# A change to a kernel

A Trainium2 kernel in raw Bass. Each change is traced through the code before it is run; then its result is given, and at the end why.

## The inputs

From the reference program:

~~~python
D_MODEL = 1024
BATCH = 1
SEQ = 512
DEPTH = 2
GRID_W = 64
CTX_LEN = 256
N_MIXERS = 2
EPS = 1e-6
NA_HEADS = 16
NA_HEAD_DIM = D_MODEL // NA_HEADS
WIN_H = 8
WIN_W = 16
HG_HEADS = 8
HG_EXPAND = 128
HG_FDIM = HG_HEADS * HG_EXPAND
HG_HEAD_V = D_MODEL // HG_HEADS
CHUNK = 64
D_FF = -(-(8 * D_MODEL) // (3 * 256)) * 256
N_NA_LAYERS = (DEPTH + 1) // 2
N_HG_LAYERS = DEPTH // 2
ATT_PATTERNS = ((128, 1), (512, 4), (2048, 16))
N_ATT_GROUPS = 3
ATT_HEADS_PER_GROUP = 4
ATT_HEAD_DIM = 128
ATT_QKV = N_ATT_GROUPS * ATT_HEADS_PER_GROUP * ATT_HEAD_DIM
ATT_OUT = ATT_HEADS_PER_GROUP * ATT_HEAD_DIM
ATT_BLOCK = 128
RET_HEADS = 4
RET_QK_DIM = D_MODEL // RET_HEADS
RET_V_DIM = D_MODEL // RET_HEADS
RET_QK = RET_HEADS * RET_QK_DIM
RET_WIDTH = RET_HEADS * RET_V_DIM
RET_CHUNK = 128
ROPE_BASE = 10000.0
NEG_INF = -1e30
SPLIT_SIZES = (ATT_QKV, ATT_QKV, ATT_QKV, ATT_OUT, RET_QK, RET_QK, RET_WIDTH, RET_WIDTH, D_MODEL, D_MODEL)
IN_WIDTH = sum(SPLIT_SIZES)
def setup_inputs(seed=0):
    out = dict(first_inputs(seed))
    for name, value in second_inputs(seed + 1).items():
        if name != "x":
            out[name + "_2"] = value
    return out
def setup_inputs(seed=0):
    import zlib
    import numpy as np
    out = dict(_drawn_inputs(seed))
    spreads = {}
    factors = {'norm1_g': 5.918,
     'norm2_g': 2.892,
     'na_q_gain': 8.0,
     'na_k_gain': 8.0,
     'na_rpb': 6.495,
     'hg_lower': 4.837,
     'hg_norm_g': 7.287,
     'norm_w_2': 8.0,
     'b_ada_2': 8.0,
     'ret_gn_w_2': 27.793,
     'final_norm_w_2': 33.733}
    for name, (base, spread) in spreads.items():
        noise = np.random.default_rng([zlib.crc32(name.encode()), seed]).standard_normal(out[name].shape)
        drawn = base * np.exp(spread * noise) if base else spread * noise
        out[name] = jnp.asarray(drawn.astype(out[name].dtype))
    for name, factor in factors.items():
        out[name] = (out[name] * factor).astype(out[name].dtype)
    return out
~~~

## The kernel

This version passes the check below. Parts that the changes do not touch are left out, as marked.

~~~python
from contextlib import ExitStack
import numpy as np
import concourse.bass as bass
from concourse import mybir
F32 = mybir.dt.float32
F32R = mybir.dt.float32r
I32 = mybir.dt.int32
U32 = mybir.dt.uint32
U8 = mybir.dt.uint8
ALU = mybir.AluOpType
ACT = mybir.ActivationFunctionType
AX_X = mybir.AxisListType.X
P = 128
D = 1024
KC = D // P
LAT, CTX = 512, 256
TOK = LAT + CTX
GRID_W = 64
ROWS = LAT // GRID_W
# ... lines 20 to 28 left out
PANEL_W = 48
RPB_PAD = 63
WIN0 = [0, 8, 24, 32]
SCAN = 128
NCH = LAT // SCAN
LEVELS = [64, 32, 16, 8, 4, 2, 1]
# ... lines 35 to 58 left out
class Schedule:
# ... lines 60 to 70 left out
    def ev(self, *stage):
        self.plan.append(stage)
# ... lines 73 to 81 left out
        for _ in range(count):
# ... lines 83 to 117 left out
        for _ in range(count):
# ... lines 119 to 148 left out
    def interleave(self, producers, mixers, chunks, tail=(), tail_chunks=0):
        for i, pieces in enumerate(producers):
            beside = tail_chunks if tail and i == len(producers) - 1 else chunks
            for j, p in enumerate(pieces):
                last = j == len(pieces) - 1
                p(then=(lambda i=i, beside=beside: self.start_background(*mixers[i], beside)) if last else None)
        if tail:
            for p in tail:
                p()
            self.end_background()
            return
        self.flush()
        self.end_background()
# ... lines 162 to 171 left out
    def na_mixer(self, i):
        self.ev("na_in", i)
        yield
        for g in range(3):
            self.ev("na_vt", i, g)
            yield
        for j in range(2):
            self.ev("na_sum", i, j)
            yield
            self.ev("na_nrm", i, j)
# ... lines 182 to 197 stand in the diff
        yield
        yield
# ... lines 200 to 208 left out
        jobs = [(d, li) for d in range(2) for li in range(len(LEVELS))]
        for s in range(len(jobs) + LAG):
            if s >= LAG:
                self.ev("hg_a", i, *jobs[s - LAG])
            if s < len(jobs):
                self.ev("hg_df", i, *jobs[s])
            if 1 <= s <= len(jobs):
                self.ev("hg_fa", i, *jobs[s - 1])
# ... lines 217 to 292 left out
    def na_pieces(self, i):
        return [lambda then, c=c, name=name: self.piece(self.io["qkv"][c * KC + i], KC, "hc", (name, i), then=then,
                                                        gate=("norm", 0) if i == 0 and c == 0 else None)
                for c, name in enumerate(("na_q", "na_k", "na_v"))]
# ... lines 297 to 319 left out
    def main(self):
# ... lines 321 to 323 left out
            self.feed(0, k)
            self.flush_late()
# ... lines 326 to 332 stand in the diff
        for m in range(KC):
            self.piece(io["na_o"][m], KC, "hc", ("res", m, 0, 2, 1), gate=("to_h", 0) if m == 0 else None)
# ... lines 335 to 342 left out
        self.interleave([self.hg_pieces(i) for i in range(HG_HEADS)], [(self.hg_mixer(i), 36) for i in range(HG_HEADS)], 5 * (KC - 1))
# ... lines 344 to 385 left out
def build(nc, io):
    ctx = ExitStack()
    with ctx:
# ... lines 389 to 395 left out
        IDENT, ONE_D, ONE_128, ONE_256, ONE_64B = (cm[:, i, :] for i in range(5))
# ... lines 397 to 399 left out
        RS = sb("rstd", [P, TOK])
# ... lines 401 to 415 left out
        with ExitStack() as st:
            OL, OC = sb("o_lat", [P, KC, LAT], F32, st), sb("o_ctx", [P, KC, CTX], F32, st)
            na_q, na_k = (ring(n, 2, [P, TOK], st) for n in ("na_q", "na_k"))
            na_v = ring("na_v", 2, [P, 10 * P], st)
            na_vt = ring("na_vt", 2, [P, 10, P], st)
            na_panel = ring("na_panel", 2, [P, ROWS, PANEL_W], st)
            na_bias = ring("na_bias", 2, [P, ROWS, 32], st)
            na_p = ring("na_p", 3, [P, 512], st)
            na_pt = ring("na_pt", 3, [P, 4, P], st)
            na_stat = ring("na_stat", 4, [P, 8], st)
            na_mask = sb("na_mask", [P, 4, 32], F32, st)
# ... lines 427 to 449 left out
        COS, SIN = sb("cos", [P, LAT]), sb("sin", [P, LAT])
# ... lines 451 to 477 left out
                YRh, YRl = sb("yr_high", [P, KC, LAT], F32R, st), sb("yr_low", [P, KC, LAT], F32R, st)
                Mh, Ml = sb("m_high", [P, KC, LAT], F32R, st), sb("m_low", [P, KC, LAT], F32R, st)
# ... lines 480 to 486 stand in the diff
        plan, pieces = sch.plan, sch.pieces
        nth, seen = {}, {}
        for ev in plan:
# ... lines 490 to 503 left out
        s_dve, s_pool = sem("s_dve_chain"), sem("s_pool_chain")
# ... lines 505 to 508 left out
        for ev in plan:
# ... lines 510 to 531 left out
        for ev in plan:
# ... lines 533 to 541 left out
        for ev in plan:
# ... lines 543 to 557 left out
        for ev in plan:
# ... lines 559 to 563 left out
        s_nmask, s_panel = sem("s_na_mask"), [sem("s_panel0"), sem("s_panel1")]
        s_qg, s_nsq, s_nvt, s_nvtc = sem("s_q_gain"), sem("s_na_square"), sem("s_na_vt_bank"), sem("s_na_vt")
        s_nsum, s_nln, s_nrs, s_nn = sem("s_na_sum"), sem("s_na_ln"), sem("s_na_rstd"), sem("s_na_normed")
        s_nbias, s_nsc, s_nadd, s_nmax = sem("s_na_bias"), sem("s_na_score"), sem("s_na_biased"), sem("s_na_max")
        s_nexp, s_np, s_ntu, s_npt = sem("s_na_exp"), sem("s_na_p"), sem("s_na_turn"), sem("s_na_pt")
        s_nva, s_no = sem("s_na_value"), sem("s_na_o")
# ... lines 570 to 590 left out
        def mix_uses(ev):
# ... lines 592 to 601 left out
            if kind == "na_sum":
                return [(s_nln, 2 * v - 1), (s_nln, 2 * v)]
# ... lines 604 to 612 stand in the diff
                return [(s_hvtc, v)]
            if kind == "hg_kt":
# ... lines 615 to 642 left out
        mix_bank, mix_before, frees = {}, {}, []
        for ev in plan:
# ... lines 645 to 650 left out
        for ev in plan:
# ... lines 652 to 680 left out
        for ev in plan:
# ... lines 682 to 687 left out
        NL = len(LEVELS)
        block = ctx.enter_context(nc.Block())
        @block.sync
        def _(e):
# ... lines 692 to 708 left out
            for ev in plan:
                kind = ev[0]
                if kind == "w":
                    n, p = ev[1], pieces[ev[1]]
                    slot, use = raw_use[ev]
                    free_raw(ev)
                    e.dma_start(raw[slot][:, 0:p.kn * P], p.src).then_inc(s_raw[slot], 16)
                elif kind == "ada":
                    _, layer, idx, k = ev
                    slot, use = raw_use[ev]
# ... lines 719 to 723 left out
                    e.dma_start(raw[slot][:, :], src).then_inc(s_raw[slot], 16)
                elif kind == "shift":
                    _, n, g, quarter = ev
                    slot, use = raw_use[ev]
                    free_raw(ev)
                    e.dma_start(raw[slot][:, :], io["shift_w"][g, quarter]).then_inc(s_raw[slot], 16)
                elif kind == "na_in":
# ... lines 731 to 737 stand in the diff
                            e.dma_start(na_panel[hh][c * ROWS:(c + 1) * ROWS, :, :], src).then_inc(s_panel[hh], 16)
                elif kind == "hg_init":
# ... lines 740 to 763 left out
        def _(e):
            e.wait_ge(s_const, 32)
            def bank(ev, t=0):
                e.wait_ge(*mix_before[(ev, t)])
                return mix_bank[(ev, t)]
            for ev in plan:
                kind = ev[0]
                if kind == "mm":
# ... lines 772 to 778 stand in the diff
                            e.wait_ge(*lat_free[n - 2])
                        older = [m for m in range(n - 2, -1, -2) if pieces[m].ctx]
                        if p.ctx and older:
                            e.wait_ge(*ctx_free[older[0]])
                    if p.gate is not None:
                        at = p.gate[1]
                        if p.gate[0] == "norm":
                            e.wait_ge(s_nl, low_before[at] + k + 1)
                        elif p.gate[0] == "to_h":
                            e.wait_ge(s_tl, 2 * (k + 1) if at == 0 else 2 * KC + k + 1)
                        elif p.gate[0] == "u":
                            e.wait_ge(s_ul, u_done[(at, p.gate[2] + k)])
                        elif p.gate[0] == "ya":
                            e.wait_ge(s_yal, ATT_H * at + k + 1)
                        elif p.gate[0] == "yr":
                            e.wait_ge(s_yrl, KC * at + k + 1)
                        elif p.gate[0] == "m":
                            e.wait_ge(s_ml, KC * at + k + 1)
# ... lines 797 to 800 left out
                    e.matmul(lat_b, a, h[:, k, :], start=start, stop=False)
# ... lines 802 to 810 left out
                elif kind == "shift":
                    _, n, g, quarter = ev
                    slot, use = raw_use[ev]
# ... lines 814 to 824 left out
                elif kind == "ssum":
                    s = ev[1]
                    parts = [(bank(ev, 0), 0, LAT)] + ([(bank(ev, 1), LAT, CTX)] if HAS_CTX[s] else [])
# ... lines 828 to 834 left out
                elif kind == "na_vt":
                    _, i, g = ev
                    n = 4 if g < 2 else 2
                    if g == 0:
                        e.wait_ge(*lat_free[by_epi[("na_v", i)]])
                        e.wait_ge(*ctx_free[by_epi[("na_v", i)]])
                    b = bank(ev)
                    for j in range(n):
                        done = e.transpose(b[:, j * P:(j + 1) * P], na_v[i % 2][:, (4 * g + j) * P:(4 * g + j + 1) * P], IDENT)
                    done.then_inc(s_nvt, 1)
                elif kind == "na_sum":
                    _, i, j = ev
                    bl, bc = bank(ev, 0), bank(ev, 1)
                    e.wait_ge(s_nsq, nth[ev])
# ... lines 849 to 891 stand in the diff
                    if g == 0:
                        e.wait_ge(*lat_free[by_epi[("hg_v", i)]])
                        e.wait_ge(*ctx_free[by_epi[("hg_v", i)]])
                    b = bank(ev)
                    for j in range(4 if g == 0 else 2):
                        done = e.transpose(b[:, j * P:(j + 1) * P], hg_v[i % 2][:, P * (4 * g + j):P * (4 * g + j) + P], IDENT)
                    done.then_inc(s_hvt, 1)
                elif kind == "hg_kt":
                    _, i, d, g = ev
                    b = bank(ev)
                    e.wait_ge(s_hkh, 2 * i + d + 1)
                    for j in range(4 if g == 0 else 2):
                        c0 = P * (4 * g + j)
                        done = e.transpose(b[:, j * P:(j + 1) * P], hg_f[(2 * i + d) % 3][:, c0:c0 + P], IDENT)
                    done.then_inc(s_hkt, 1)
                elif kind == "hg_st":
                    _, i, d = ev
                    order = list(range(NCH)) if d == 0 else list(range(NCH))[::-1]
                    b = bank(ev)
# ... lines 911 to 917 left out
                elif kind == "hg_a":
# ... lines 919 to 926 left out
                    else:
                        job = NL * (2 * i + d) + li
# ... lines 929 to 1030 left out
        def _(e):
            e.wait_ge(s_const, 32)
            table = [None]
            def act(out, in_, func, **kw):
                name = TABLES.get(func, table[0])
                if name != table[0]:
                    table[0] = name
                    e.preload_act_table_set(name)
                return e.activation(out, in_, func, **kw)
            for ev in plan:
# ... lines 1041 to 1050 left out
                elif kind == "w":
                    n, p = ev[1], pieces[ev[1]]
                    slot, use = raw_use[ev]
# ... lines 1054 to 1057 left out
                elif kind == "sq":
                    _, s, k = ev
                    dst = RS if k == 0 else sqr[(k - 1) % 2]
# ... lines 1061 to 1068 left out
                    if HAS_CTX[s]:
                        done = act(dst[:, LAT:TOK], XC[:, k, :], ACT.Square)
                    done.then_inc(s_sq, 1)
                elif kind == "rstd":
                    s = ev[1]
                    w = TOK if HAS_CTX[s] else LAT
                    before = sum(2 if HAS_CTX[t] else 1 for t in range(s))
                    e.wait_ge(s_ssum, s + 1)
                    act(RS[:, 0:LAT], mix_bank[(("ssum", s), 0)][:, 0:LAT], ACT.Ln, bias=v_col("eps")).then_inc(s_rln, 1)
                    if HAS_CTX[s]:
                        act(RS[:, LAT:TOK], mix_bank[(("ssum", s), 1)][:, 0:CTX], ACT.Ln, bias=v_col("eps")).then_inc(s_rln, 1)
                    e.wait_ge(s_rln, before + (2 if HAS_CTX[s] else 1))
                    act(RS[:, 0:w], RS[:, 0:w], ACT.Exp, scale=-0.5).then_inc(s_rstd, 1)
                elif kind == "norm":
                    s = ev[1]
                    layer, idx = NORM_OF[s]
                    parts = [(HhL, 0, LAT)] + ([(HhC, LAT, CTX)] if HAS_CTX[s] else [])
                    e.wait_ge(s_mod, mod_nth[(layer, idx)])
                    for k in range(KC):
                        for j, (h, lo, w) in enumerate(parts):
                            col = j if layer < 2 else 0
                            e.wait_ge(s_nt, part_before[s] + len(parts) * k + j + 1)
                            act(h[:, k, :], tmp[k % 2][:, lo:lo + w], ACT.Identity, bias=mod[layer][:, idx, k, col:col + 1]).then_inc(s_nh, 1)
# ... lines 1092 to 1098 stand in the diff
                        e.wait_ge(s_hout, k + 1)
# ... lines 1100 to 1106 stand in the diff
                        grid = lat_b.rearrange("p (r c) -> p r c", c=GRID_W)
# ... lines 1108 to 1118 stand in the diff
                                e.wait_ge(s_nvt, 3 * (i - 1))
                            for t in range(4):
                                dst = na_v[i % 2][:, t * 2 * P:(t + 1) * 2 * P].rearrange("p (r c) -> p r c", c=32)
                                done = e.copy(dst, grid[:, :, WIN0[t]:WIN0[t] + 32])
                            done.then_inc(s_la, 1)
                    elif what == "ffn_a":
# ... lines 1125 to 1130 left out
                        act(t[:, 0:LAT], lat_b, ACT.Silu).then_inc(s_la, 1)
                        if p.ctx:
                            act(t[:, LAT:TOK], ctx_b, ACT.Silu).then_inc(s_ca, 1)
                    elif what == "ffn_u":
# ... lines 1135 to 1137 left out
                        e.copy(UH[layer][:, mm, :], o[:, 0:LAT]).then_inc(s_uh, 1)
                        if p.ctx:
                            e.wait_ge(*ctx_free[n])
                            e.copy(UhC[:, mm, :], o[:, LAT:TOK]).then_inc(s_uh, 1)
# ... lines 1142 to 1147 left out
                    elif what in ("hg_f0", "hg_f1"):
                        use = 2 * p.epi[1] + int(what[-1])
# ... lines 1150 to 1159 left out
                    elif what == "keep":
# ... lines 1161 to 1164 left out
                        dst = kept_buf(name, head)[:, :]
# ... lines 1166 to 1178 left out
                    elif what == "pr":
                        _, layer, m = p.epi
                        e.wait_ge(s_ma, KC * layer + m + 1)
                        e.copy(Mh[:, m, :], tmp[m % 2][:, 0:LAT]).then_inc(s_mh, 1)
# ... lines 1183 to 1190 left out
                elif kind == "na_nrm":
                    _, i, j = ev
                    v = nth[ev]
                    bl, bc = mix_bank[(("na_sum", i, j), 0)], mix_bank[(("na_sum", i, j), 1)]
                    if v > 1:
                        e.wait_ge(s_nn, v - 1)
                    e.wait_ge(s_nsum, v)
                    act(RS[:, 0:LAT], bl[:, :], ACT.Ln, bias=v_col("eps")).then_inc(s_nln, 1)
                    e.wait_ge(s_nln, 2 * v - 1)
                    act(RS[:, 0:LAT], RS[:, 0:LAT], ACT.Exp, scale=-0.5)
                    act(RS[:, LAT:TOK], bc[:, 0:CTX], ACT.Ln, bias=v_col("eps")).then_inc(s_nln, 1)
# ... lines 1202 to 1224 stand in the diff
                    act(small[:, 5, :], small[:, 3, :], ACT.Exp).then_inc(s_lbx, 1)
                elif kind == "hg_gate":
                    i = ev[1]
                    for d in range(2):
                        use = 2 * i + d
                        n = by_epi[("hg_f%d" % d, i)]
                        t, k = hg_f[use % 3], hg_k[use % 3]
                        if use >= 3:
                            e.wait_ge(s_ha, ha_last[divmod(use - 3, 2)])
# ... lines 1234 to 1277 left out
                elif kind == "hg_fa":
                    _, i, d, li = ev
                    job = NL * (2 * i + d) + li
# ... lines 1281 to 1304 left out
                elif kind == "at_sc":
                    v = nth[ev]
                    s, ss = at_s[(v - 1) % 2], at_stat[(v - 1) % 4]
# ... lines 1308 to 1351 left out
        def _(e):
# ... lines 1353 to 1356 left out
            for ev in plan:
                kind = ev[0]
                if kind == "w":
                    n, p = ev[1], pieces[ev[1]]
                    slot, use = raw_use[ev]
# ... lines 1362 to 1364 left out
                elif kind == "ada":
                    _, layer, idx, k = ev
                    slot, use = raw_use[ev]
# ... lines 1368 to 1372 left out
                    for c in range(streams(layer, idx)):
                        if n_ada > 0:
                            e.wait_ge(s_ada, n_ada)
                        e.scalar_tensor_tensor(ada_x[:, :], raw[slot][:, :], 1.0, cb[:, c, :], ALU.mult, ALU.mult,
                                               accum_out=mod[layer][:, idx, k, c:c + 1]).then_inc(s_ada, 1)
                        n_ada += 1
                elif kind == "mod":
                    _, layer, idx = ev
                    ncol = streams(layer, idx)
                    bias = v_col("ada_b", layer * 48 + idx * 8, 8) if layer < 2 else v_col("b_ada2", (layer - 2) * 24 + idx * 8, 8)
# ... lines 1383 to 1396 left out
                elif kind == "norm":
# ... lines 1398 to 1403 left out
                    for k in range(KC + 1):
# ... lines 1405 to 1411 left out
                        if k > 0:
                            for j, (x, h, l, lo, w) in enumerate(parts):
                                col = j if layer < 2 else 0
                                e.wait_ge(s_nh, part_before[s] + len(parts) * (k - 1) + j + 1)
                                done = e.scalar_tensor_tensor(l[:, k - 1, :], tmp[(k - 1) % 2][:, lo:lo + w], mod[layer][:, idx, k - 1, col:col + 1],
                                                              h[:, k - 1, :].bitcast(F32), ALU.add, ALU.subtract)
                            done.then_inc(s_nl, 1)
                elif kind == "to_h":
                    _, which, k = ev
                    if which == 0:
                        e.wait_ge(s_th, 2 * k + 1)
                        e.tensor_tensor(HlL[:, k, :], OL[:, k, :], HhL[:, k, :].bitcast(F32), ALU.subtract).then_inc(s_tl, 1)
                        e.wait_ge(s_th, 2 * k + 2)
                        e.tensor_tensor(HlC[:, k, :], OC[:, k, :], HhC[:, k, :].bitcast(F32), ALU.subtract).then_inc(s_tl, 1)
                    else:
                        e.wait_ge(s_th, 2 * KC + k + 1)
# ... lines 1428 to 1434 stand in the diff
                        e.wait_ge(s_mod, mod_nth[(layer, idx)])
                        e.wait_ge(s_mm, n + 1)
                        e.scalar_tensor_tensor(XL[:, m, :], lat_b, mod[layer][:, idx, m, 0:1], XL[:, m, :], ALU.mult, ALU.add).then_inc(s_lv, 1)
                        if p.ctx:
                            e.scalar_tensor_tensor(XC[:, m, :], ctx_b, mod[layer][:, idx, m, 1:2], XC[:, m, :],
                                                   ALU.mult, ALU.add).then_inc(s_cd, 1)
# ... lines 1441 to 1447 stand in the diff
                        e.tensor_copy(t[:, base:base + CTX], ctx_b).then_inc(s_cd, 1)
                    elif what == "ffn_u":
# ... lines 1450 to 1456 left out
                        e.tensor_tensor(o[:, 0:LAT], t[:, 0:LAT], lat_b, ALU.mult).then_inc(s_lv, 1)
                        e.wait_ge(s_uh, u_done[(layer, m)] - (1 if p.ctx else 0))
                        e.tensor_tensor(UL[layer][:, mm, :], o[:, 0:LAT], UH[layer][:, mm, :].bitcast(F32), ALU.subtract).then_inc(s_ul, 1)
                        if p.ctx:
                            e.wait_ge(*ctx_free[a])
                            e.tensor_tensor(o[:, LAT:TOK], t[:, LAT:TOK], ctx_b, ALU.mult).then_inc(s_cd, 1)
                            e.wait_ge(s_uh, u_done[(layer, m)])
                            e.tensor_tensor(UlC[:, mm, :], o[:, LAT:TOK], UhC[:, mm, :].bitcast(F32), ALU.subtract).then_inc(s_ul, 1)
                    elif what in ("hg_f0", "hg_f1"):
                        use = 2 * p.epi[1] + int(what[-1])
                        if use >= 3:
                            e.wait_ge(s_hkt, 2 * (use - 3) + 2)
                        e.wait_ge(s_mm, n + 1)
                        e.tensor_copy(hg_f[use % 3][:, LAT:TOK], ctx_b).then_inc(s_cd, 1)
                    elif what == "hg_v":
# ... lines 1472 to 1475 left out
                        e.tensor_copy(hg_v[i % 2][:, LAT:TOK], ctx_b).then_inc(s_cd, 1)
                    elif what == "pa":
# ... lines 1478 to 1482 left out
                        e.tensor_tensor(tmp[m % 2][:, 0:LAT], gates2[0][:, :], lat_b, ALU.mult).then_inc(s_lv, 1)
                    elif what == "pr":
# ... lines 1485 to 1489 left out
                        e.tensor_tensor(g, g, lat_b, ALU.mult).then_inc(s_lv, 1)
                        e.wait_ge(*lat_free[n])
                        e.tensor_tensor(o, o, g, ALU.add).then_inc(s_ma, 1)
                        e.wait_ge(s_mh, v)
                        e.tensor_tensor(Ml[:, m, :], o, Mh[:, m, :].bitcast(F32), ALU.subtract).then_inc(s_ml, 1)
                elif kind == "na_vt":
# ... lines 1496 to 1502 stand in the diff
                elif kind == "na_nrm":
                    _, i, j = ev
                    t, gain = ((na_q[i % 2], qg8), (na_k[i % 2], v_col("kg")))[j]
                    if i == 0:
                        e.wait_ge(s_qg, 1)
# ... lines 1508 to 1545 stand in the diff
                    e.tensor_tensor(t_[1], a0, a1, ALU.max).then_inc(s_dve, 1)
                    own += 1
                    e.wait_ge(s_dve, own)
# ... lines 1549 to 1551 left out
                    e.tensor_tensor(t_[6], t_[4], t_[5], ALU.add).then_inc(s_dve, 1)
                    e.wait_ge(s_dve, own + 1)
                    e.reciprocal(t_[7], t_[6]).then_inc(s_dve, 1)
                    e.wait_ge(s_dve, own + 2)
                    e.tensor_tensor(t_[8], t_[4], t_[7], ALU.mult).then_inc(s_dve, 1)
                    e.tensor_tensor(t_[9], t_[5], t_[7], ALU.mult).then_inc(s_dve, 1)
                    e.wait_ge(s_dve, own + 4)
                    e.tensor_tensor(t_[10], t_[8], t_[9], ALU.add).then_inc(s_dve, 1)
                    e.wait_ge(s_dve, own + 5)
                    e.tensor_tensor(lbs[:, 0, :], t_[10], t_[8], ALU.subtract).then_inc(s_dve, 1)
                    own += 6
                    e.wait_ge(s_dve, own)
                    e.tensor_scalar(lbs[:, 1, :], lbs[:, 0, :], -1.0, 1.0, ALU.mult, ALU.add).then_inc(s_lb, 1)
                elif kind == "hg_gate":
# ... lines 1566 to 1571 left out
                    for d in range(2):
                        use = 2 * i + d
# ... lines 1574 to 1581 left out
                elif kind == "hg_ln":
# ... lines 1583 to 1591 left out
                    for lo, w in ((0, LAT), (LAT, CTX)):
                        at = slice(lo, lo + w) if d == 0 else slice(lo + w - 1, lo - 1 if lo else None, -1)
# ... lines 1594 to 1608 left out
                elif kind == "hg_st":
                    _, i, d = ev
                    order = list(range(NCH)) if d == 0 else list(range(NCH))[::-1]
                    b, ss, ebs = mix_bank[(ev, 0)], hg_st[d], hg_eb[d]
# ... lines 1613 to 1625 left out
                elif kind == "hg_fa":
                    _, i, d, li = ev
                    job = NL * (2 * i + d) + li
# ... lines 1629 to 1637 left out
                elif kind == "hg_a":
                    _, i, d, li = ev
                    b, at = mix_bank[(ev, 0)], hg_a[d]
# ... lines 1641 to 1679 left out
                elif kind == "ang_red":
                    _, d, c = ev
                    dst = (SIN, COS)[d]
# ... lines 1683 to 1689 left out
                elif kind == "ang_clamp":
                    dst = (SIN, COS)[ev[1]]
# ... lines 1692 to 1702 left out
                elif kind == "at_sc":
# ... lines 1704 to 1706 left out
                    s, ss = at_s[(v - 1) % 2], at_stat[(v - 1) % 4]
# ... lines 1708 to 1768 left out
                elif kind == "re_out":
# ... lines 1770 to 1773 left out
                    for c in range(2):
                        o = re_o[c][:, :]
                        e.scalar_tensor_tensor(o, o, v_col("rgn", layer * 8 + 2 * r + c), RS[:, 0:LAT], ALU.mult, ALU.mult).then_inc(s_dve, 1)
                        own += 1
                        e.wait_ge(s_dve, own)
# ... lines 1779 to 1788 left out
        def _(e):
            own = 0
            for ev in plan:
                kind = ev[0]
                if kind == "sq":
                    _, s, k = ev
                    w = TOK if HAS_CTX[s] else LAT
                    if 1 <= k <= KC - 2:
                        if k > 1:
                            e.wait_ge(s_gadd, 6 * s + k - 1)
# ... lines 1799 to 1816 stand in the diff
                        words = tmp[u % 2][:, 0:n * P].bitcast(U32).rearrange("p (l t) -> p l t", t=P)
                        e.wait_ge(s_hml[u % 2], 16 * (u // 2 + 1))
                        e.tensor_copy(hg_mask[:, d, lo:lo + n, :], words).then_inc(s_hm, 1)
                elif kind == "hg_df":
                    _, i, d, li = ev
                    job, m = NL * (2 * i + d) + li, LEVELS[li]
                    bv, dv = hg_view(hg_b[d], li), hg_view(hg_d[job % 2], li)
                    first, second = bv[:, :, 0, :], bv[:, :, 1, :]
                    ref = bv[:, :, 0, m - 1:m] if d == 0 else bv[:, :, 1, 0:1]
                    ref = ref.broadcast_to([P, LAT // (2 * m), m])
# ... lines 1827 to 1830 left out
                    if job >= 2:
                        e.wait_ge(s_hx, job - 1)
# ... lines 1833 to 1941 left out
~~~

## The check

Each version is built for the chip and then run in the instruction-level simulator with its race detector on. The run must end, and the outputs must be finite and agree with the reference within bounds. A version can fail by a data race, a semaphore race, a deadlock, NaN or inf, wrong values, a read of memory that it has not written, or a refusal by the build. The simulator fills memory that was never written with NaN and refuses most reads of bytes that still belong to an earlier tile.

## Change 1, to the kernel above

~~~diff
--- before.py
+++ after.py
@@ -182,16 +182,15 @@
             yield
         for _ in range(NORM_STEPS):
             yield
-        jobs = [(hh, ti) for hh in range(2) for ti in range(5)]
-        for s in range(len(jobs) + 4):
-            if s < len(jobs):
-                self.ev("na_sc", i, *jobs[s])
+        for s in range(5 + 2):
+            if s < 5:
+                self.ev("na_sc", i, s)
                 yield
-            if 2 <= s < len(jobs) + 2:
-                self.ev("na_tu", i, *jobs[s - 2])
+            if s >= 2:
+                self.ev("na_va", i, s - 2)
                 yield
-            if s >= 4:
-                self.ev("na_va", i, *jobs[s - 4])
+            if 1 <= s <= 5:
+                self.ev("na_tu", i, s - 1)
                 yield
     def hg_mixer(self, i):
         self.ev("hg_gate", i)
@@ -326,7 +325,7 @@
         self.first_shift()
         self.preload(2)
         self.norm(0, 0, 0)
-        self.interleave([self.na_pieces(i) for i in range(KC)], [(self.na_mixer(i), 45) for i in range(KC)], 3 * (KC - 1))
+        self.interleave([self.na_pieces(i) for i in range(KC)], [(self.na_mixer(i), 32) for i in range(KC)], 3 * (KC - 1))
         self.preload(2)
         for k in range(KC):
             self.ev("to_h", 0, k)
@@ -480,7 +479,7 @@
         with ExitStack() as st:
             y_out = sb("y_out", [P, KC, LAT], F32, st)
         banks = [ctx.enter_context(nc.psum_tensor(f"bank{i}", [P, 512], F32)) for i in range(8)]
-        MIX = (4, 5, 6, 7)
+        MIX = (3, 4, 5, 6, 7)
         def v_col(name, i=0, n=1):
             return vec[:, VEC[name] + i:VEC[name] + i + n]
         sch = Schedule(io)
@@ -604,9 +603,9 @@
             if kind == "na_vt":
                 return [(s_nvtc, v)]
             if kind == "na_sc":
-                return [(s_nexp, v)]
+                return [(s_nexp, 2 * v - 1), (s_nexp, 2 * v)]
             if kind == "na_tu":
-                return [(s_npt, v)]
+                return [(s_npt, 2 * v - 1), (s_npt, 2 * v)]
             if kind == "na_va":
                 return [(s_no, v)]
             if kind == "hg_vt":
@@ -731,7 +730,7 @@
                     i = ev[1]
                     for hh in range(2):
                         if i > 0:
-                            e.wait_ge(s_nbias, 8 * (i - 1) + 4 * hh + 4)
+                            e.wait_ge(s_nbias, 8 * (i - 1) + 7 + hh)
                         for c in range(16):
                             at = io["rpb"].offset + (2 * i + hh) * 15 * RPB_PAD + 7 * RPB_PAD + 31 - 16 - c
                             src = bass.AP(tensor=io["rpb"].tensor, offset=at, ap=[[RPB_PAD, ROWS], [-RPB_PAD, ROWS], [1, PANEL_W]])
@@ -772,7 +771,7 @@
                     _, n, k = ev
                     p = pieces[n]
                     hi, lo = w_hi[n % 2], w_lo[n % 2]
-                    lat_b, ctx_b = banks[n % 2][:, :], banks[2 + n % 2][:, 0:CTX]
+                    lat_b, ctx_b = banks[n % 2][:, :], banks[2][:, n % 2 * CTX:n % 2 * CTX + CTX]
                     if k == 0:
                         e.wait_ge(s_lo, n + 1)
                         if n >= 2:
@@ -849,43 +848,50 @@
                     e.matmul(bl[:, :], ONE_64B, sqr[j][:, 0:LAT], start=True, stop=True)
                     e.matmul(bc[:, 0:CTX], ONE_64B, sqr[j][:, LAT:TOK], start=True, stop=True).then_inc(s_nsum, 1)
                 elif kind == "na_sc":
-                    _, i, hh, ti = ev
-                    rows = slice(64 * hh, 64 * hh + 64)
+                    _, i, ti = ev
                     q, k = na_q[i % 2], na_k[i % 2]
+                    both = [(bank(ev, hh), slice(64 * hh, 64 * hh + 64)) for hh in range(2)]
+                    if ti == 0:
+                        e.wait_ge(s_nn, 2 * i + 2)
+                    for part in range(2):
+                        for b, rows in both:
+                            if ti == 4:
+                                at = slice(LAT + P * part, LAT + P * part + P)
+                            else:
+                                at = slice(ti * P, (ti + 1) * P)
+                            if ti < 4 and part == 0:
+                                ks = k[rows, 0:LAT].rearrange("p (r c) -> p r c", c=GRID_W)[:, :, WIN0[ti]:WIN0[ti] + 32]
+                            else:
+                                ks = k[rows, LAT:TOK]
+                            done = e.matmul(b[:, CTX * part:CTX * part + CTX], q[rows, at], ks, start=True, stop=True)
+                            if part == 1:
+                                done.then_inc(s_nsc, 1)
+                elif kind == "na_tu":
+                    _, i, ti = ev
+                    for hh in range(2):
+                        job = 2 * (nth[ev] - 1) + hh
+                        b = bank(ev, hh)
+                        e.wait_ge(s_np, job + 1)
+                        for j in range(4):
+                            done = e.transpose(b[:, j * P:(j + 1) * P], na_p[job % 3][:, j * P:(j + 1) * P], IDENT)
+                        done.then_inc(s_ntu, 1)
+                elif kind == "na_va":
+                    _, i, ti = ev
+                    job, vt = 2 * (nth[ev] - 1), na_vt[i % 2]
                     b = bank(ev)
-                    if (hh, ti) == (0, 0):
-                        e.wait_ge(s_nn, 2 * i + 2)
-                    if ti < 4:
-                        ks = k[rows, 0:LAT].rearrange("p (r c) -> p r c", c=GRID_W)[:, :, WIN0[ti]:WIN0[ti] + 32]
-                        e.matmul(b[:, 0:CTX], q[rows, ti * P:(ti + 1) * P], ks, start=True, stop=True)
-                        e.matmul(b[:, CTX:512], q[rows, ti * P:(ti + 1) * P], k[rows, LAT:TOK], start=True, stop=True).then_inc(s_nsc, 1)
-                    else:
-                        for t in range(2):
-                            done = e.matmul(b[:, CTX * t:CTX * t + CTX], q[rows, LAT + P * t:LAT + P * t + P], k[rows, LAT:TOK],
-                                            start=True, stop=True)
-                        done.then_inc(s_nsc, 1)
-                elif kind == "na_tu":
-                    slot = (nth[ev] - 1) % 3
-                    b = bank(ev)
-                    e.wait_ge(s_np, nth[ev])
-                    for j in range(4):
-                        done = e.transpose(b[:, j * P:(j + 1) * P], na_p[slot][:, j * P:(j + 1) * P], IDENT)
-                    done.then_inc(s_ntu, 1)
-                elif kind == "na_va":
-                    _, i, hh, ti = ev
-                    slot, vt = (nth[ev] - 1) % 3, na_vt[i % 2]
-                    b = bank(ev)
-                    if (hh, ti) == (0, 0):
+                    if ti == 0:
                         e.wait_ge(s_nvtc, 3 * i + 3)
-                    e.wait_ge(s_npt, nth[ev])
-                    if ti < 4:
-                        for j in range(4):
-                            t = 2 * ti + j if j < 2 else 6 + j
-                            done = e.matmul(b[:, 0:P], vt[:, t, :], na_pt[slot][:, j, :], start=j == 0, stop=j == 3)
-                    else:
-                        for t in range(2):
-                            for j in range(2):
-                                done = e.matmul(b[:, P * t:P * t + P], vt[:, 8 + j, :], na_pt[slot][:, 2 * t + j, :], start=j == 0, stop=j == 1)
+                    e.wait_ge(s_npt, job + 2)
+                    for t in range(1 if ti < 4 else 2):
+                        for j in range(4 if ti < 4 else 2):
+                            for hh in range(2):
+                                rows = slice(64 * hh, 64 * hh + 64)
+                                if ti < 4:
+                                    tile, turned, last = 2 * ti + j if j < 2 else 6 + j, j, 3
+                                else:
+                                    tile, turned, last = 8 + j, 2 * t + j, 1
+                                done = e.matmul(b[rows, P * t:P * t + P], vt[:, tile, rows], na_pt[(job + hh) % 3][:, turned, :],
+                                                start=j == 0, stop=j == last)
                     done.then_inc(s_nva, 1)
                 elif kind == "hg_vt":
                     _, i, g = ev
@@ -1092,7 +1098,7 @@
                 elif kind == "to_h":
                     _, which, k = ev
                     if which == 0:
-                        e.wait_ge(s_no, 10 * (k + 1))
+                        e.wait_ge(s_no, 5 * (k + 1))
                         e.copy(HhL[:, k, :], OL[:, k, :]).then_inc(s_th, 1)
                         e.copy(HhC[:, k, :], OC[:, k, :]).then_inc(s_th, 1)
                     else:
@@ -1100,7 +1106,7 @@
                         e.copy(HhL[:, k, :], YL[:, k, :]).then_inc(s_th, 1)
                 elif kind == "epi":
                     n, p = ev[1], pieces[ev[1]]
-                    lat_b, ctx_b = banks[n % 2][:, :], banks[2 + n % 2][:, 0:CTX]
+                    lat_b, ctx_b = banks[n % 2][:, :], banks[2][:, n % 2 * CTX:n % 2 * CTX + CTX]
                     what = p.epi[0]
                     if what in ("na_q", "na_k", "na_v"):
                         i = p.epi[1]
@@ -1108,11 +1114,11 @@
                         e.wait_ge(s_mm, n + 1)
                         if what == "na_q":
                             if i >= 2:
-                                e.wait_ge(s_nva, 10 * (i - 1))
+                                e.wait_ge(s_nva, 5 * (i - 1))
                             e.copy(na_q[i % 2][:, 0:LAT].rearrange("p (c r) -> p r c", r=ROWS), grid).then_inc(s_la, 1)
                         elif what == "na_k":
                             if i >= 2:
-                                e.wait_ge(s_nva, 10 * (i - 1))
+                                e.wait_ge(s_nva, 5 * (i - 1))
                             e.copy(na_k[i % 2][:, 0:LAT], lat_b).then_inc(s_la, 1)
                         else:
                             if i >= 2:
@@ -1202,23 +1208,25 @@
                     e.wait_ge(s_nln, 2 * v)
                     act(RS[:, LAT:TOK], RS[:, LAT:TOK], ACT.Exp, scale=-0.5).then_inc(s_nrs, 1)
                 elif kind == "na_sc":
-                    _, i, hh, ti = ev
-                    v = nth[ev]
-                    b, pp, ss = mix_bank[(ev, 0)], na_p[(v - 1) % 3], na_stat[(v - 1) % 4]
+                    _, i, ti = ev
                     n = 1 if ti < 4 else 2
                     w = 512 // n
-                    if v > 3:
-                        e.wait_ge(s_ntu, v - 3)
-                    e.wait_ge(s_nmax, v)
-                    for t in range(n):
-                        done = act(pp[:, t * w:t * w + w], b[:, t * w:t * w + w], ACT.Exp, bias=ss[:, t:t + 1], accum_out=ss[:, 2 + t:3 + t])
-                    done.then_inc(s_nexp, 1)
+                    for hh in range(2):
+                        job = 2 * (nth[ev] - 1) + hh
+                        b, pp, ss = mix_bank[(ev, hh)], na_p[job % 3], na_stat[job % 4]
+                        if job >= 3:
+                            e.wait_ge(s_ntu, job - 2)
+                        e.wait_ge(s_nmax, job + 1)
+                        for t in range(n):
+                            done = act(pp[:, t * w:t * w + w], b[:, t * w:t * w + w], ACT.Exp, bias=ss[:, t:t + 1], accum_out=ss[:, 2 + t:3 + t])
+                        done.then_inc(s_nexp, 1)
                 elif kind == "na_tu":
-                    v = nth[ev]
-                    if v > 3:
-                        e.wait_ge(s_nva, v - 3)
-                    e.wait_ge(s_ntu, v)
-                    e.copy(na_pt[(v - 1) % 3][:, :, :], mix_bank[(ev, 0)][:, :].rearrange("p (a c) -> p a c", c=P)).then_inc(s_npt, 1)
+                    for hh in range(2):
+                        job = 2 * (nth[ev] - 1) + hh
+                        if job >= 3:
+                            e.wait_ge(s_nva, (job - 3) // 2 + 1)
+                        e.wait_ge(s_ntu, job + 1)
+                        e.copy(na_pt[job % 3][:, :, :], mix_bank[(ev, hh)][:, :].rearrange("p (a c) -> p a c", c=P)).then_inc(s_npt, 1)
                 elif kind == "hg_init":
                     e.wait_ge(s_lb, 1)
                     act(small[:, 4, :], small[:, 2, :], ACT.Exp)
@@ -1428,7 +1436,7 @@
                         e.tensor_tensor(HlL[:, k, :], YL[:, k, :], HhL[:, k, :].bitcast(F32), ALU.subtract).then_inc(s_tl, 1)
                 elif kind == "epi":
                     n, p = ev[1], pieces[ev[1]]
-                    lat_b, ctx_b = banks[n % 2][:, :], banks[2 + n % 2][:, 0:CTX]
+                    lat_b, ctx_b = banks[n % 2][:, :], banks[2][:, n % 2 * CTX:n % 2 * CTX + CTX]
                     what = p.epi[0]
                     if what == "res":
                         _, m, layer, idx, stats = p.epi
@@ -1441,7 +1449,7 @@
                     elif what in ("na_q", "na_k", "na_v"):
                         i = p.epi[1]
                         if i >= 2:
-                            e.wait_ge(*((s_nvt, 3 * (i - 1)) if what == "na_v" else (s_nva, 10 * (i - 1))))
+                            e.wait_ge(*((s_nvt, 3 * (i - 1)) if what == "na_v" else (s_nva, 5 * (i - 1))))
                         t = {"na_q": na_q, "na_k": na_k, "na_v": na_v}[what][i % 2]
                         base = 8 * P if what == "na_v" else LAT
                         e.wait_ge(s_mm, n + 1)
@@ -1496,7 +1504,7 @@
                     _, i, g = ev
                     n = 4 if g < 2 else 2
                     if g == 0 and i >= 2:
-                        e.wait_ge(s_nva, 10 * (i - 1))
+                        e.wait_ge(s_nva, 5 * (i - 1))
                     e.wait_ge(s_nvt, nth[ev])
                     e.tensor_copy(na_vt[i % 2][:, 4 * g:4 * g + n, :],
                                   mix_bank[(ev, 0)][:, 0:n * P].rearrange("p (a c) -> p a c", c=P)).then_inc(s_nvtc, 1)
@@ -1508,38 +1516,41 @@
                     e.wait_ge(s_nrs, nth[ev])
                     e.scalar_tensor_tensor(t[:, :], t[:, :], gain, RS[:, :], ALU.mult, ALU.mult).then_inc(s_nn, 1)
                 elif kind == "na_sc":
-                    _, i, hh, ti = ev
-                    v = nth[ev]
-                    b, pp, ss = mix_bank[(ev, 0)], na_p[(v - 1) % 3], na_stat[(v - 1) % 4]
+                    _, i, ti = ev
                     n = 1 if ti < 4 else 2
                     w = 512 // n
-                    if ti < 4:
-                        use = 8 * i + 4 * hh + ti
-                        e.wait_ge(s_nbias, use + 1)
-                        e.wait_ge(s_nsc, v)
-                        e.tensor_tensor(b[:, 0:CTX], b[:, 0:CTX], na_bias[use % 2][:, :, :].rearrange("p a b -> p (a b)"),
-                                        ALU.add).then_inc(s_nadd, 1)
-                        e.wait_ge(s_nadd, use + 1)
-                    else:
-                        e.wait_ge(s_nsc, v)
-                    e.tensor_reduce(ss[:, 0:n], b[:, :].rearrange("p (a c) -> p a c", a=n), AX_X, ALU.max, negate=True).then_inc(s_nmax, 1)
-                    e.wait_ge(s_nexp, v)
-                    e.reciprocal(ss[:, 4:4 + n], ss[:, 2:2 + n]).then_inc(s_dve, 1)
-                    own += 1
-                    e.wait_ge(s_dve, own)
-                    for t in range(n):
-                        done = e.tensor_scalar(pp[:, t * w:t * w + w], pp[:, t * w:t * w + w], ss[:, 4 + t:5 + t], None, ALU.mult)
-                    done.then_inc(s_np, 1)
+                    for hh in range(2):
+                        job = 2 * (nth[ev] - 1) + hh
+                        b, ss = mix_bank[(ev, hh)], na_stat[job % 4]
+                        if ti < 4:
+                            use = 8 * i + 2 * ti + hh
+                            e.wait_ge(s_nbias, use + 1)
+                            e.wait_ge(s_nsc, job + 1)
+                            e.tensor_tensor(b[:, 0:CTX], b[:, 0:CTX], na_bias[use % 2][:, :, :].rearrange("p a b -> p (a b)"),
+                                            ALU.add).then_inc(s_nadd, 1)
+                            e.wait_ge(s_nadd, use + 1)
+                        else:
+                            e.wait_ge(s_nsc, job + 1)
+                        e.tensor_reduce(ss[:, 0:n], b[:, :].rearrange("p (a c) -> p a c", a=n), AX_X, ALU.max, negate=True).then_inc(s_nmax, 1)
+                    for hh in range(2):
+                        job = 2 * (nth[ev] - 1) + hh
+                        pp, ss = na_p[job % 3], na_stat[job % 4]
+                        e.wait_ge(s_nexp, job + 1)
+                        e.reciprocal(ss[:, 4:4 + n], ss[:, 2:2 + n]).then_inc(s_dve, 1)
+                        own += 1
+                        e.wait_ge(s_dve, own)
+                        for t in range(n):
+                            done = e.tensor_scalar(pp[:, t * w:t * w + w], pp[:, t * w:t * w + w], ss[:, 4 + t:5 + t], None, ALU.mult)
+                        done.then_inc(s_np, 1)
                 elif kind == "na_va":
-                    _, i, hh, ti = ev
-                    rows = slice(64 * hh, 64 * hh + 64)
+                    _, i, ti = ev
                     b = mix_bank[(ev, 0)]
                     e.wait_ge(s_nva, nth[ev])
                     if ti < 4:
-                        dst = OL[rows, i, :].rearrange("p (r c) -> p c r", c=GRID_W)[:, 16 * ti:16 * ti + 16, :]
-                        e.tensor_copy(dst, b[rows, 0:P].rearrange("p (c r) -> p c r", r=ROWS)).then_inc(s_no, 1)
+                        dst = OL[:, i, :].rearrange("p (r c) -> p c r", c=GRID_W)[:, 16 * ti:16 * ti + 16, :]
+                        e.tensor_copy(dst, b[:, 0:P].rearrange("p (c r) -> p c r", r=ROWS)).then_inc(s_no, 1)
                     else:
-                        e.tensor_copy(OC[rows, i, :], b[rows, 0:CTX]).then_inc(s_no, 1)
+                        e.tensor_copy(OC[:, i, :], b[:, 0:CTX]).then_inc(s_no, 1)
                 elif kind == "hg_init":
                     a0, a1 = v_col("hl", 0, 16), v_col("hl", 16, 16)
                     t_ = [small[:, j, :] for j in range(12)]
@@ -1799,18 +1810,19 @@
                         e.wait_ge(s_sq, KC * s + k + 1)
                         e.tensor_tensor(RS[:, 0:w], RS[:, 0:w], sqr[(k - 1) % 2][:, 0:w], ALU.add).then_inc(s_gadd, 1)
                 elif kind == "na_sc":
-                    _, i, hh, ti = ev
+                    _, i, ti = ev
                     if ti == 4:
                         continue
-                    use = 8 * i + 4 * hh + ti
                     off = 16 + WIN0[ti] - 16 * ti
-                    if use == 0:
-                        e.wait_ge(s_nmask, 16)
-                    if use >= 2:
-                        e.wait_ge(s_nadd, use - 1)
-                    e.wait_ge(s_panel[hh], 256 * (i + 1))
-                    e.tensor_tensor(na_bias[use % 2][:, :, :], na_panel[hh][:, :, off:off + 32],
-                                    na_mask[:, ti:ti + 1, :].broadcast_to([P, ROWS, 32]), ALU.add).then_inc(s_nbias, 1)
+                    for hh in range(2):
+                        use = 8 * i + 2 * ti + hh
+                        if use == 0:
+                            e.wait_ge(s_nmask, 16)
+                        if use >= 2:
+                            e.wait_ge(s_nadd, use - 1)
+                        e.wait_ge(s_panel[hh], 256 * (i + 1))
+                        e.tensor_tensor(na_bias[use % 2][:, :, :], na_panel[hh][:, :, off:off + 32],
+                                        na_mask[:, ti:ti + 1, :].broadcast_to([P, ROWS, 32]), ALU.add).then_inc(s_nbias, 1)
                 elif kind == "hg_init":
                     for u in range(4):
                         d, lo, n = u // 2, (0, 4)[u % 2], (4, 3)[u % 2]
~~~

### Trace

1. Hunks in order.
   - Mixer plan: one `na_sc`, `na_va` and `na_tu` event per `ti` serves both heads, ordered sc(s), va(s-2), tu(s-1).
   - `main`: pacing constant 45 becomes 32.
   - `MIX`: bank 3 is added to banks 4 to 7.
   - `mix_uses`: two banks each for `na_sc` and `na_tu`, on `s_nexp` and `s_npt`.
   - Sync: the panel wait on `s_nbias`.
   - PE `mm`, ACT `epi`, DVE `epi`: `ctx_b` moves to halves of bank 2.
   - PE `na_sc`, `na_tu`, `na_va`: row tiles, transposes, column tiles.
   - `to_h` and the na epilogues: ten per head becomes five for `s_no` and `s_nva`.
   - ACT and DVE `na_sc`, ACT `na_tu`, DVE `na_va`, Pool bias: job numbering by head, and whole-partition copies to `OL` and `OC`.

2. Mixer plan. The order is sc0, sc1, tu0, sc2, va0, tu1, sc3, va1, tu2, sc4, va2, tu3, va3, tu4, va4. Could ACT deadlock, since `if job >= 3: e.wait_ge(s_ntu, job - 2)` now looks forward? In sc1, job 3 needs `s_ntu` >= 1, from tu0, which stands later. PE issues the sc1 scores and then tu0, which needs `s_np` >= 1. DVE produced that inside sc0, which ACT had already served. In sc2, job 5 needs `s_ntu` 3 from tu1; PE first runs va0, needing `s_npt` >= 2, and ACT's tu0 comes before sc2. In sc4, job 9 needs 7 from the first half of tu3, which needs `s_np` 7 from DVE's sc3. No cycle arises within the mixer.

3. Pieces of the next head may stand between sc(s) and tu(s-1). A cycle needs a `mm` there that waits on an ACT or DVE event also placed there. `lat_free[n - 2]` reaches two pieces back, and the distance in the plan is one or two background steps. The exact placement of `w` and `epi` is in lines left out, so the printed lines show no cycle. Whether 32 equals the exact number of yields is likewise hidden with `NORM_STEPS`; the yields removed are 30 and those added 15.

4. Bank rotation, taken as a round robin over `MIX`; the assignment lines are left out. Five uses per steady trip make each event meet its own predecessor. va(s-2) follows va(s-3), freed by `s_no`; tu(s-1) follows tu(s-2), freed by `s_npt`. In the first trip tu0 takes the last `na_sum` bank and the first sc0 bank, freed by `s_nln` and `s_nexp` 1. At the tail va3 takes sc4's first bank and tu4 takes sc4's second and va2's. Each release stands earlier than its use, so the rotation closes.

5. The panel wait: head 0's last use in mixer i-1 is `8(i-1) + 6`, count `8(i-1) + 7`; head 1's is one more. `8 * (i - 1) + 7 + hh` matches. Pool waits `s_nadd >= use - 1` before reusing one of two bias slots, and DVE numbers uses identically as `8 * i + 2 * ti + hh`. Closed.

6. PE `na_sc`: the two heads use SBUF rows 0-63 and 64-127, hence different row tiles. The Trainium skill's PSUM page says different row tiles must not write one bank at once. `bank(ev, 0)` and `bank(ev, 1)` are separate banks under the rotation. Each head's second matmul increments `s_nsc`, giving 2v-1 and then 2v, and DVE waits for `job + 1`. Closed.

7. PE `na_va`: can the two interleaved accumulation groups clear each other's written bits? The outputs are `b[rows, ...]`, partitions 0-63 and 64-127, which are disjoint quadrants. For `ti == 4`, t=1 starts after t=0 has been accumulated, so clearing bits leaves finished data alone. The stationary operand is [128, 64] and the moving one [128, 128]; `b[:, 0:CTX]` is fully written for ti 4, and `b[:, 0:P]` for the others. Both heads' rows are therefore written before the full-height copy.

8. Slot reuse. `na_p` slot `job % 3` waits for `s_ntu` job-2, which completes job-3. `na_pt` waits for `s_nva` `(job - 3) // 2 + 1`: job 5 reuses job 2's slot, read by va1, and waits for 2. va1 needs `s_npt` 4 from tu1, which is earlier. `na_stat` has four slots; DVE has awaited `s_nexp` of job-4 before it rewrites that slot. `s_nva` and `s_no` now rise five per head, so `5 * (i - 1)` and `5 * (k + 1)` are the right totals.

9. The `ctx_b` hunks. Piece n's context sum now lies in `banks[2][:, n % 2 * CTX:n % 2 * CTX + CTX]`: even pieces in columns 0-255, odd pieces in 256-511 of the same 2 KiB bank, on all partitions. Does a later `start` spoil an earlier sum? Pieces run one after another on PE, so piece n+1's clear comes after piece n's last accumulation. The values are safe.

10. Is a read of one half ordered against writes of the other? Take pieces 0 and 1, `na_q` and `na_k` of head 0. After `s_mm` reaches 1, DVE runs `e.tensor_copy(t[:, base:base + CTX], ctx_b).then_inc(s_cd, 1)`, reading bank 2 columns 0-255. PE meanwhile enters piece 1. Its waits at k == 0 are `s_lo`, `lat_free[n - 2]` only if n >= 2, and `ctx_free[older[0]]` with `older = [m for m in range(n - 2, -1, -2) if pieces[m].ctx]`. For n = 1 that range is empty.

11. A middle pair: n = 4 waits for the context release of piece 2, never of piece 3. Piece 3's DVE copy can be in progress while piece 4's matmuls write the other half. In step 10's pair no wait in the printed PE lines makes piece 1 wait for `s_cd` of piece 0; the context matmul itself is in lines 802 to 810, left out. Before the change, parity chose between banks 2 and 3, so waiting on the same parity was enough. Now it orders columns but not the bank.

12. Are disjoint columns enough? The Trainium skill's PSUM page states that a TensorE write and a VectorE read in one bank and quadrant collide even at disjoint columns, raise an error and can return wrong data; it asks for ordering by bank and quadrant. All four quadrants are shared here. Could timing alone separate them? Step 11's PE and DVE streams carry no semaphore between the two accesses, so nothing orders them, whatever the delay from the latent matmuls placed first.

13. Remaining places: bank 3 is vacated in all three printed definitions of `ctx_b`. Lines left out could name bank 3 directly; nothing printed does.

14. Weighing. The new job counts, slot reuse and column tiles close, and the forward `s_ntu` wait shows no cycle. The one fault found is the unordered use of bank 2 by PE for piece n+1 and by DVE for piece n, met from the first pair of attention pieces. The forecast is a PSUM bank conflict. The remaining doubt is whether the detector judges by bank or only by bytes, since the bytes are disjoint.

Verdict before the run: it fails with a data race (chance of passing: 36 in 100).

### Result

The version failed with a data race.

~~~text
PsumBankConflict: PSUM bank conflict (core 0): DVE READ(bank2) and the earlier PE WRITE(bank2) both use PSUM bank 2, partitions 0-31, and nothing orders them: the earlier instruction is PE instruction #140 and engine DVE is only synchronized with PE instructions through #116.
Prior Instruction I-1698 :  PE Matmult out=[dt.float32@bank2_set+256:[[512, 128], [1, 256]]] in=[dt.float32r@h_high_ctx_set+768:[[2048, 128], [1, 256]], dt.float32r@w_low1_set+384:[[1024, 128], [1, 128]]] start_tensor_calc=False stop_tensor_calc=False tile_size=(128, 128) tile_position=(0, 0) 
Current Instruction I-24622 : DVE TensorCopy wait:S[s_piece]>=1 out=[dt.float32@na_q0_set+512:[[768, 128], [1, 256]]] in=[dt.float32@bank2_set:[[512, 128], [1, 256]]]  update:S[s_ctx_bank_dve]++1
~~~

## Trying a fix

Steps 10 to 12 found this fault. The message's DVE TensorCopy reads `bank2_set` for piece 0 after `s_piece` >= 1; PE #140, with `w_low1`, writes `bank2_set+256`, while DVE knows PE only through #116. A repair must give adjacent pieces separate context banks, so `MIX` must release bank 3.

~~~diff
--- before.py
+++ after.py
@@ -480,5 +480,5 @@
             y_out = sb("y_out", [P, KC, LAT], F32, st)
         banks = [ctx.enter_context(nc.psum_tensor(f"bank{i}", [P, 512], F32)) for i in range(8)]
-        MIX = (3, 4, 5, 6, 7)
+        MIX = (4, 5, 6, 7)
         def v_col(name, i=0, n=1):
             return vec[:, VEC[name] + i:VEC[name] + i + n]
@@ -772,5 +772,5 @@
                     p = pieces[n]
                     hi, lo = w_hi[n % 2], w_lo[n % 2]
-                    lat_b, ctx_b = banks[n % 2][:, :], banks[2][:, n % 2 * CTX:n % 2 * CTX + CTX]
+                    lat_b, ctx_b = banks[n % 2][:, :], banks[2 + n % 2][:, 0:CTX]
                     if k == 0:
                         e.wait_ge(s_lo, n + 1)
@@ -1107,5 +1107,5 @@
                 elif kind == "epi":
                     n, p = ev[1], pieces[ev[1]]
-                    lat_b, ctx_b = banks[n % 2][:, :], banks[2][:, n % 2 * CTX:n % 2 * CTX + CTX]
+                    lat_b, ctx_b = banks[n % 2][:, :], banks[2 + n % 2][:, 0:CTX]
                     what = p.epi[0]
                     if what in ("na_q", "na_k", "na_v"):
@@ -1437,5 +1437,5 @@
                 elif kind == "epi":
                     n, p = ev[1], pieces[ev[1]]
-                    lat_b, ctx_b = banks[n % 2][:, :], banks[2][:, n % 2 * CTX:n % 2 * CTX + CTX]
+                    lat_b, ctx_b = banks[n % 2][:, :], banks[2 + n % 2][:, 0:CTX]
                     what = p.epi[0]
                     if what == "res":
~~~

Adjacent pieces use different context banks again, so the same-parity wait suffices. The paired heads stay. The new risk is four mixer banks for five uses a trip: the second bank of tu(s-1) follows the first of sc(s), whose exponential needs only the older tu(s-2); va3 follows the second of sc4, released after the first half of tu3. No cycle appears if the left-out assignment is a round robin. A hidden fault of the paired tiles remains possible. Chance of passing: 77 in 100.

The patched version passed the check.

The run confirms that separate context banks remove the reported conflict; it did not test the `MIX` and `ctx_b` hunks singly, and the patched version was not run on a chip. The patch cures the fault and gives up the fifth mixer bank. "A repair must give adjacent pieces separate context banks" is too strong: a wait for the neighbour's context release would also order them. The exponential "needs only the older tu(s-2)" omits `s_nmax`. The round robin was assumed from left-out lines.

## Why change 1 failed

PSUM accesses by two engines have to be ordered by bank and quadrant, as the Trainium skill's PSUM page asks; disjoint columns do not exempt them. Before the change, `banks[2 + n % 2]` kept neighbouring pieces in different banks, so a wait on the same parity sufficed.

A chip would be exposed too: the PSUM page reports that a TensorE write and a VectorE access overlapping in one bank and quadrant collide even at disjoint columns, end the run with status 1004 and mostly give the reader wrong data.

The trace in hindsight. The forecast was right. Steps 10 to 12 decided it. Steps 1 and 8 miscount in one phrase: ten and five are totals per mixer `i`, which serves two heads (`for hh in range(2)`), not per head; the thresholds they check are still right. Steps 3 and 10 likewise write "head" where they mean a mixer's pair of heads, which changes nothing in their argument. The result settles the doubt in step 14: the checker judges by bank, since the two column ranges are disjoint. Step 4 assumed a round robin whose assignment lines are left out; step 3 rested on hidden placement of `w` and `epi`, and steps 11 and 13 noted left-out lines. The failing run stopped at the first conflict, so it did not report on step 11's later pair, pieces 3 and 4. The patched version keeps the regrouped mixer and returns to four mixing banks.

To carry over. When two alternating PSUM accumulators are packed into halves of one bank, check that waits written for same-parity reuse also order the neighbouring piece's TensorE writes against the other half's readers, because PSUM conflicts go by bank and quadrant and not by column.
